# A change to a kernel

A Trainium2 kernel in raw Bass. Each change is traced through the code before it is run; then its result is given, and at the end why.

## The inputs

From the reference program:

~~~python
D_MODEL = 1024
BATCH = 1
SEQ = 1024
DEPTH = 2
CHUNK = 64
N_META = 16
Q_BLOCK = 128
A_HEADS = 4
A_DH = 64
A_DV = 2 * A_DH
A_QK = A_HEADS * 2 * A_DH
A_W = A_HEADS * A_DV
B_HEADS = 8
B_DH = 64
B_W = B_HEADS * B_DH
EVEN_W = A_W + B_W
EVEN_SPLITS = (A_QK, A_QK, A_W, A_W, B_W, B_W, B_W, B_W)
EVEN_IN = 2 * A_QK + 2 * A_W + 4 * B_W
C_HEADS = 8
C_NOPE = 128
C_ROPE = 64
C_DV = 128
C_QK = C_NOPE + C_ROPE
Q_LORA = 512
KV_LORA = 256
C_W = C_HEADS * C_DV
ODD_SPLITS = (Q_LORA, KV_LORA, C_ROPE, C_W)
ODD_IN = Q_LORA + KV_LORA + C_ROPE + C_W
ROPE_THETA = 10000.0
LN_EPS = 1e-5
RMS_EPS = 1e-6
ALPHA = (2.0 * DEPTH) ** 0.25
BETA = (8.0 * DEPTH) ** -0.25
N_EVEN = (DEPTH + 1) // 2
N_ODD = DEPTH // 2
kernel_name = "hybrid_diff_stickbreak_mla_streaming"
_drawn_inputs = setup_inputs
def setup_inputs(seed: int = 0) -> dict:
    key = jax.random.key(seed)
    k = jax.random.split(key, 18)
    n = jax.random.normal
    f32 = jnp.float32
    return {
        "x": n(k[0], (BATCH, SEQ, D_MODEL), f32),
        "meta": n(k[1], (N_META, D_MODEL), f32),
        "ln_g": 1.0 + 0.02 * n(k[2], (DEPTH, D_MODEL), f32),
        "ln_b": 0.02 * n(k[3], (DEPTH, D_MODEL), f32),
        "ev_w_in": n(k[4], (N_EVEN, D_MODEL, EVEN_IN), f32) * D_MODEL ** -0.5,
        "ev_w_out": n(k[5], (N_EVEN, EVEN_W, D_MODEL), f32) * (EVEN_W ** -0.5 * BETA),
        "ev_lam_q1": 0.1 * n(k[6], (N_EVEN, A_DH), f32),
        "ev_lam_k1": 0.1 * n(k[7], (N_EVEN, A_DH), f32),
        "ev_lam_q2": 0.1 * n(k[8], (N_EVEN, A_DH), f32),
        "ev_lam_k2": 0.1 * n(k[9], (N_EVEN, A_DH), f32),
        "ev_subln": 1.0 + 0.02 * n(k[10], (N_EVEN, A_DV), f32),
        "od_w_in": n(k[11], (N_ODD, D_MODEL, ODD_IN), f32) * D_MODEL ** -0.5,
        "od_q_norm": 1.0 + 0.02 * n(k[12], (N_ODD, Q_LORA), f32),
        "od_w_uq": n(k[13], (N_ODD, Q_LORA, C_HEADS * C_QK), f32) * Q_LORA ** -0.5,
        "od_kv_norm": 1.0 + 0.02 * n(k[14], (N_ODD, KV_LORA), f32),
        "od_w_ukv": n(k[15], (N_ODD, KV_LORA, C_HEADS * (C_NOPE + C_DV)), f32) * KV_LORA ** -0.5,
        "od_w_out": n(k[16], (N_ODD, C_W, D_MODEL), f32) * (C_W ** -0.5 * BETA),
    }
def setup_inputs(seed=0):
    import zlib
    import numpy as np
    out = dict(_drawn_inputs(seed))
    spreads = {}
    factors = {'meta': 4.227,
     'ev_lam_q1': 64.0,
     'ev_lam_k1': 6.28,
     'ev_lam_q2': 4.479,
     'ev_lam_k2': 8.0,
     'ev_subln': 8.0,
     'od_q_norm': 8.0,
     'od_w_uq': 2.98,
     'od_kv_norm': 8.0}
    for name, (base, spread) in spreads.items():
        noise = np.random.default_rng([zlib.crc32(name.encode()), seed]).standard_normal(out[name].shape)
        drawn = base * np.exp(spread * noise) if base else spread * noise
        out[name] = jnp.asarray(drawn.astype(out[name].dtype))
    for name, factor in factors.items():
        out[name] = (out[name] * factor).astype(out[name].dtype)
    return out
~~~

## The kernel

This version passes the check below. Parts that the changes do not touch are left out, as marked.

~~~python
import concourse.bass as bass
from concourse import mybir
from collections import namedtuple
from contextlib import ExitStack
import math
import numpy as np
F32 = mybir.dt.float32
F32R = mybir.dt.float32r
BF16 = mybir.dt.bfloat16
ALU = mybir.AluOpType
ACT = mybir.ActivationFunctionType
AX_X = mybir.AxisListType.X
META, SEQ, D = 16, 1024, 1024
TOK = META + SEQ
KD = D // 128
CHUNK = 64
# ... lines 17 to 19 left out
NB = SEQ // 128
A_UNITS, B_UNITS, HEADS = 4, 4, 8
UNITS = A_UNITS + B_UNITS
X_FIRST = {(k0, c0): n for n, (k0, _, c0, _) in enumerate(X_PIECES)}
DH = 64
SCALE64 = DH ** -0.5
SLOPES = [2.0 ** (-8.0 * (h + 1) / A_UNITS) for h in range(A_UNITS)]
# ... lines 27 to 32 left out
NRING = 3
SCORE_BANKS = ((2, 3, 4), (2, 3, 4))
TURN_BANKS = ((5, 6), (5, 6), (5, 6))
META_Q = NB
# ... lines 37 to 45 left out
    return list(CHUNKS)
def query_cols(i):
    return (0, META) if i == META_Q else (META + 128 * i, 128)
# ... lines 49 to 62 stand in the diff
LAT_NORMS = [(kind, c) for kind in ("ncq", "nckv") for c in range(len(CHUNKS))]
LAT_NORM_AT = {s: n for n, s in enumerate(LAT_NORMS)}
NO_HI = ("v0", "vn", "cq", "ckv")
KT_OF = {"q0": KD, "k0": KD, "v0": KD, "g0": KD, "cq": KD, "ckv": KD, "kpe": KD, "g1": KD,
         "kn": KVL_T, "vn": KVL_T, "qn": QL_T, "qr": QL_T}
def proj(kind, u):
    return [("P", kind, u, c) for c in range(len(CHUNKS))]
def between(a, b):
    return [step for pair in zip(a, b) for step in pair]
# ... lines 72 to 85 stand in the diff
P_OWNER = ["pool" if GROUPS[g][1] == "C" else "dve"
           for g, i, slot in TSTEPS]
FIRST_B = min(t for t in range(len(TSTEPS)) if GROUPS[TSTEPS[t][0]][1] == "B")
def kind_of(t):
    return GROUPS[TSTEPS[t][0]][1]
def unit_groups(layer, u):
    return [g for g in range(len(GROUPS)) if GROUPS[g][0] == layer and GROUPS[g][2] == u]
def chunk_of(i):
    q0, _ = query_cols(i)
    return next(c for c, (c0, w) in enumerate(CHUNKS) if q0 + 128 <= c0 + w)
# ... lines 96 to 151 left out
OUT_TILES = [[k for k in order if k < KD - 1] + [KD - 1] for order in WO_ORDER]
EARLY_WO = 4
FILLS = [O_STEPS[:2], O_STEPS[NB + 1:NB + 1 + 2]]
WO_OWNER = [["dve" if k in (1,2,) else "pool" for k in range(KD)], ["dve" if k % 3 == 1 else "pool" for k in range(KD)]]
TABLE_NS = 1283
NEAR = {"pe": 0, "act": 0, "dve": 0, "pool": 0, "sp": 0}
RANK = {"pe": "SXTVp", "act": "TSEYQPW", "dve": "PTSMCYFWO", "pool": "CDGQVWO", "sp": "FLO"}
class Lines:
    def __init__(self, banks, table):
        self.table = table
        self.lines, self.ended, self.turns, self.turned = {}, {}, [], {}
# ... lines 163 to 165 left out
    def put(self, engine, line, step, ns, after=(), tail=0, table=None):
        self.lines.setdefault((engine, line), []).append((step, ns, [k for k in after if k], tail, table))
    def load(self, table):
        return TABLE_NS if table not in (None, self.table) else 0
    def put_turned(self, step, *parts):
        self.turned[step] = parts
# ... lines 172 to 174 left out
        if any(key not in self.ended for key in after):
            return None
        return max([self.free[engine]] + [self.ended[key] + 60 * (key[0] != engine) for key in after])
    def run(self):
        while True:
            best = None
            for engine in RANK:
                heads = []
                for rank, line in enumerate(RANK[engine]):
                    steps = self.lines.get((engine, line))
                    at = self.begins(engine, line, steps[0][2]) if steps else None
# ... lines 186 to 188 left out
                if heads:
                    first = min(heads)[0] + NEAR[engine]
                    at, rank, line = min((h for h in heads if h[0] <= first), key=lambda h: h[1])
# ... lines 192 to 195 left out
            at, engine, line = best
            step, ns, _, tail, table = self.lines[engine, line].pop(0)
# ... lines 198 to 209 left out
def first_tiles(i):
    return (i + 2) // 2
def weave(layer):
    L = Lines(len(TURN_BANKS[layer]), "exp" if layer else None)
    units = range(HEADS if layer else UNITS)
    groups = [g for u in units for g in unit_groups(layer, u)]
# ... lines 216 to 220 left out
        c0, w = CHUNKS[c]
# ... lines 222 to 233 left out
    for n, s in enumerate(s_steps):
        _, t, m, c = s
        g, i, slot = TSTEPS[t]
        _, kind, u, head, _ = GROUPS[g]
        chunks = score_chunks(i)
        w = chunks[c][1]
        after = [freed(s_steps[n - len(banks)])] if n >= len(banks) else []
# ... lines 241 to 259 left out
        if c == len(chunks) - 1 and m == maps_of(kind) - 1:
# ... lines 261 to 263 left out
            elif kind == "C":
                L.put("dve", "C", ("C", t), 260, [("act", ("E", t, 0))], 90)
                cut = META + 128 * first_tiles(i) if slot else 0
                if slot:
                    L.put("pool", "C", ("C", t, 0), 0.84 * cut + 184, [("dve", ("C", t))], 70)
                L.put("pool", "C", ("C", t), 0.84 * (n_all - cut) + 184, [("dve", ("C", t))], 70)
            else:
                L.put("dve", "C", ("C", t), 2.45 * n_all + 50, [("act", s), emptied(g)], 90)
    ring, stored = [], []
    for g in groups:
# ... lines 274 to 296 stand in the diff
        over = ("dve", ("Y", g - 1)) if g > groups[0] else None
# ... lines 298 to 304 stand in the diff
                                            evacuated(("P", "g0", u, max(chunk_of(i) for i in blocks)))], 70)
                if u < UNITS - 1:
                    L.put("sp", "F", y, 65, [("pool", y)], 2500)
                    stored.append(y)
        elif kind == "C":
            L.put("dve", "Y", y, 330, [("pe", ring[-1]), ("sp", ("L", u)) if u else None], 90)
# ... lines 311 to 314 left out
        if kind == "A" and g == unit_groups(0, u)[-1]:
# ... lines 316 to 319 left out
        if kind == "C" and g == unit_groups(1, u)[-1] and u + 1 < HEADS:
# ... lines 321 to 324 left out
    def weight(n):
        kind, u = WEIGHTS[n]
# ... lines 327 to 329 left out
        stored = []
        if kind == "y":
            stored = [("sp", ("Y", unit_groups(layer, UNITS - 2)[-1]))]
# ... lines 333 to 341 left out
    for at, k in enumerate(WO_ORDER[layer]):
# ... lines 343 to 365 left out
    for s in within:
        _, kind, u, c = s
        c0, w = CHUNKS[c]
        before = [read(within[turn[s] - 2])] if turn[s] >= 2 else []
# ... lines 370 to 388 left out
        if kind not in NO_HI:
            wait = []
            if kind == "g0" and c == 0 and u >= 1:
                wait = [("dve", ("P", "rms0", u - 1, 2)) if u - 1 < A_UNITS else ("pool", ("Y", unit_groups(0, u - 1)[-1]))]
# ... lines 393 to 412 left out
        if kind in ("q0", "qr"):
            L.put("pool", "Q", s, 1400 if kind == "q0" else 900, [("dve", s)], 70)
        if kind in ("v0", "vn") and c == 2:
# ... lines 416 to 455 left out
    for layer in range(2):
# ... lines 457 to 522 left out
T_TURN, RING, _t, _r = {}, {}, 0, 0
# ... lines 524 to 526 left out
        T_TURN[_s] = _t
        _t += 1
    if _s[0] == "T":
        T_TURN[_s[1], _s[2]] = _t
# ... lines 531 to 537 left out
T_BANK, T_BEFORE, _had = [], [], {}
# ... lines 539 to 550 left out
STORES = [s for s in ORDER["sp"] if s[0] in ("F", "Y")]
STORE_AT = {s: n for n, s in enumerate(STORES)}
# ... lines 553 to 562 left out
def trunk_kernel(nc, ht, x, meta, w0, wo0, w1, wuq_n, wuq_r, wukv, wo1, lng, lnb, lam, subln,
# ... lines 564 to 568 left out
    with ctx:
        def sem(name):
            return ctx.enter_context(nc.semaphore(name))
        def sb(name, shape, dt, where=ctx):
            return where.enter_context(nc.sbuf_tensor(name, shape, dt))
# ... lines 574 to 578 left out
        eye = sb("eye", [128, 128], F32)
# ... lines 580 to 585 left out
        st = ExitStack()
        kst = sb("kst", [128, 2, 2, TOK], F32R, st)
        ot = sb("ot", [128, TOK], F32, st)
        vtok = sb("vtok", [128, 2, 2, 9, 128], F32R, st)
        qst = sb("qst", [128, 2, 2, TOK], F32R, st)
        vt = sb("vt", [128, TOK], F32, st)
        gate = sb("gate", [128, TOK], F32, st)
        sq = sb("sq", [128, TOK], F32, st)
# ... lines 594 to 600 stand in the diff
        st2 = ExitStack()
        xin = sb("xin", [128, KD, TOK], F32, st2)
        st2.close()
        ring = sb("ring", [128, NRING, 2, 512], F32R, st)
        tb = sb("tb", [128, 2, 2, TOK], F32, st)
        pb = sb("pb", [128, 2, 2, TOK], F32, st)
        st.close()
        st = ExitStack()
# ... lines 609 to 611 left out
        st.close()
        st = ExitStack()
        h1t = sb("h1t", [128, 2, KD, TOK], F32R, st)
        st2 = ExitStack()
        sb("pad_to_res", [128, 2, D], F32, st2)
        res = sb("res", [128, 2, D], F32, st2)
        sb("pad_to_tb", [128, 236 + TOK // 2 + 64], F32, st2)
        xres = sb("xres", [128, 2, D], F32, st2)
        lngb = sb("lngb", [128, 2, D], F32, st2)
        st2.close()
        st2 = ExitStack()
        lraw = sb("lraw", [128, QL_T + KVL_T, TOK], F32, st2)
        gtmp = sb("gtmp", [128, 2, TOK], F32, st2)
        st2.close()
        st.close()
        st = ExitStack()
# ... lines 628 to 637 left out
        kpe = sb("kpe", [128, TOK], F32R, st)
# ... lines 639 to 642 left out
        st = ExitStack()
# ... lines 644 to 649 left out
        bank = [ctx.enter_context(nc.psum_tensor(f"bank{n}", [128, 512], F32)) for n in range(8)]
        PO = bank[7]
        lat = {"ncq": (0, QL_T, 1), "nckv": (QL_T, KVL_T, 1 + QL_T)}
        L0T = dict(ring=ring, pb=pb, vtok=vtok, vt=vt, gate=gate, ot=ot)
        L1T = dict(ring=ring1, pb=pb1, vtok=vtok1, vt=vt1, gate=gate1, ot=ot1)
# ... lines 655 to 660 stand in the diff
        names = """consts const_pool x_in_0 x_in_1 x_in_2 x_in_3 x_in_4 x_in_5 x_in_6 x_in_7 x_hi x_split
            w_raw_0 w_raw_1 w_ready y_split wo_hi wo_split_pool wo_split_dve
            wo_in_0 wo_in_1 wo_in_2 wo_in_3 wo_in_4 wo_in_5 wo_in_6 wo_in_7 proj_done proj_hi proj_evac proj_read rotated rms_log rms_inverse q_copied lat_sq lat_add lat_sum lat_root lat_norm lat_split
            s_done s_free_dve s_free_act max_ready exp_done inverted v_cleared v_stepped y_gated p_ready_dve p_ready_pool
            tr_done tr_hi tr_lo pv_done o_tmp o_evac sq_done unit_done y_stored_0 y_stored_1
# ... lines 666 to 668 left out
        S = {n: sem(n) for n in names}
# ... lines 670 to 677 left out
        def slot(name, n):
            return S[f"{name}_{n % 2}"]
        def arrived(eng, name, n):
            eng.wait_ge(slot(name, n), 16 * (n // 2 + 1))
# ... lines 682 to 685 left out
        lo_hi = lambda ap: ap.bitcast(F32)
# ... lines 687 to 708 left out
        LAST0 = last_turn("g0", UNITS - 1)
        LAST1 = last_turn("qn", HEADS - 1)
        def last_store(layer):
# ... lines 712 to 718 stand in the diff
                while issued[0] <= min(upto, len(WEIGHTS) - 1):
                    n = issued[0]
# ... lines 721 to 732 left out
                    sp.dma_start(dst, src).then_inc(slot("w_raw", n), 16)
                    issued[0] += 1
            def out_weight(layer, k):
                if layer == 0 and k == 0:
                    sp.wait_ge(S["s_done"], S_CHUNK[GROUP_STEPS[unit_groups(0, UNITS - 2)[-1]][-1], 0, 2] + 1)
                if layer == 0 and k == 2:
                    g = unit_groups(0, UNITS - 2)[-1]
                    sp.wait_ge(S["pv_done"], RING[g, len(turns_of(GROUPS[g][4])) - 1] + 1)
# ... lines 741 to 759 left out
            for s in ORDER["sp"]:
# ... lines 761 to 764 left out
                if s[0] == "P":
                    if s == ("P", "cq", 0, 0):
                        sp.wait_ge(S["tr_lo"], T_TURN[("O", 0, NB - 1), 1] + 1)
                        all_arrived(sp, "h_stored", NB)
                        sp.dma_start(ropet[:, :, :], rope).then_inc(S["rope_in"], 16)
                    if s[1] == "g1" and s[3] == len(CHUNKS) - 1:
                        sp.wait_ge(S["proj_evac"], EVAC_AT[s])
                        sp.dma_start(gd[s[2], :, META:TOK], gtmp[:, s[2] % 2, META:TOK]).then_inc(slot("g_stored", s[2]), 16)
                if s in STORE_AT:
# ... lines 774 to 777 left out
                    else:
                        layer, kind, u, head, _ = GROUPS[s[1]]
# ... lines 780 to 785 left out
                    sp.dma_start(dst, src).then_inc(slot("y_stored", STORE_AT[s]), 16)
                if s[0] == "L":
                    if s[1] == 0:
                        all_arrived(sp, "g_stored", HEADS)
                    else:
                        sp.wait_ge(S["o_evac"], unit_groups(1, s[1] - 1)[-1] + 1)
                    sp.dma_start(gate1[:, META:TOK], gd[s[1], :, META:TOK]).then_inc(S["g_loaded"], 16)
# ... lines 793 to 820 left out
        def _(pool):
            step = [0]
# ... lines 823 to 874 left out
            def clear_meta_values(layer):
# ... lines 876 to 882 left out
                    ins = nc.gpsimd.tensor_scalar(bufs(layer)["vtok"][:, :, part, 0, :],
                                                  eye[:, :].unsqueeze(1).to_broadcast([128, 2, 128]), 0.0, 0.0,
                                                  ALU.mult, ALU.mult)
# ... lines 886 to 888 left out
                if layer:
                    pool.wait_ge(S["v_cleared"], 2)
                    one_row = eye[DH:128, DH:DH + NB].unsqueeze(2).to_broadcast([128 - DH, NB, CHUNK])
                    for h in range(2):
                        to = qpe[DH:128, h, 1, META:TOK].rearrange("p (b two c) -> p b two c", two=2, c=CHUNK)
# ... lines 894 to 910 left out
            def copy_queries(s):
# ... lines 912 to 916 left out
                for m in range(2):
                    if kind == "q0":
                        to, from_ = qst[64:128, m, :, cc], qst[0:64, m, :, cc]
                    elif m == 0:
                        to, from_ = qpe[64:128, m, 0, cc], qpe[0:64, m, 0, cc]
                    else:
                        to, from_ = qpe[0:64, m, 0, cc], qpe[64:128, m, 0, cc]
# ... lines 924 to 928 left out
            def hide_keys():
                settled()
                all_arrived(pool, "h_stored", NB)
                one_row = eye[DH:128, DH:DH + NB].unsqueeze(2).to_broadcast([128 - DH, NB, CHUNK])
                to = kpe2[DH:128, META:TOK].rearrange("p (b two c) -> p b two c", two=2, c=CHUNK)
                nc.gpsimd.tensor_scalar(kpe2[DH:128, 0:META], eye[DH:128, 0:META], 0.0, 1.0, ALU.mult, ALU.mult)
                for half in range(2):
                    ins = nc.gpsimd.tensor_scalar(to[:, :, half, :], one_row, MASKED * half, 1.0, ALU.mult, ALU.mult)
                ins.then_inc(S["hide_rows"], 1)
                pool.wait_ge(S["hide_rows"], 1)
            def step_values(u):
# ... lines 940 to 942 left out
                pool.wait_ge(S["tr_done"], T_TURN["VT", 0, u - 1, 2] + 1)
                if u > A_UNITS + 1:
                    pool.wait_ge(S["o_evac"], unit_groups(0, u - 2)[-1] + 1)
# ... lines 946 to 954 left out
                pool.wait_ge(S["v_stepped"], u - A_UNITS + 1)
            def gate_group(g):
                _, _, u, _, blocks = GROUPS[g]
# ... lines 958 to 966 left out
            cleared = [0]
            weighted = [0]
# ... lines 969 to 978 stand in the diff
                        clear_meta_values(1)
                if s[0] == "P" and s[1] in ("q0", "qr"):
                    copy_queries(s)
                if s[0] == "LM" and s[3] == LAT_TILES[s[1]] - 2:
                    (t0, nt, _), (c0, w) = lat[s[1]], CHUNKS[s[2]]
                    tiles, cc = slice(t0, t0 + nt), slice(c0, c0 + w)
                    pool.wait_ge(S["lat_norm"], LAT_NORM_AT[s[1:3]] + 1)
                    split(big[:, 0, tiles, cc], big[:, 1, tiles, cc], lraw[:, tiles, cc]).then_inc(S["lat_split"], 1)
# ... lines 987 to 1006 left out
                if s[0] == "O":
                    layer, b = s[1], s[2]
                    n = O_AT[s]
                    from_ = split_[0]
# ... lines 1011 to 1014 left out
        def p_ready(eng, t, less=0):
            eng.wait_ge(S["p_ready_" + P_OWNER[t]], P_COUNT[t] - less)
        def p_free(eng, g):
            if g >= 2:
                eng.wait_ge(S["tr_done"], LAST_T[g - 2] + 1)
# ... lines 1020 to 1042 stand in the diff
            def split_x():
                for n, (k0, kn, c0, w) in enumerate(X_PIECES):
                    if n == len(X_PIECES) - 2:
# ... lines 1046 to 1048 left out
                    A(big[:, 0, ks, c0:c0 + w], xin[:, ks, c0:c0 + w], ACT.Copy).then_inc(S["x_hi"], 1)
            def square(kind, c, j):
                t0, nt, _ = lat[kind]
                c0, w = CHUNKS[c]
                if c == 0 and j == 0:
                    act.wait_ge(S["proj_evac"], last_evac(*(("cq", QL_T - 1) if kind == "ncq" else ("ckv", KVL_T - 1))))
                    act.wait_ge(S["proj_evac"], last_evac("kpe", 0))
# ... lines 1056 to 1064 left out
            def root(kind, c):
                src = lat_bank(kind, c)[:, 0:CHUNKS[c][1]]
                act.wait_ge(S["lat_sum"], LAT_NORM_AT[kind, c] + 1)
                A(src, src, ACT.Sqrt, bias=eps[:, 0:1], scale=1.0 / (128 * lat[kind][1])).then_inc(S["lat_root"], 1)
            def evacuate(s):
# ... lines 1070 to 1083 left out
                elif kind == "g0":
                    if c == 0 and u >= 1:
                        if u - 1 < A_UNITS:
                            act.wait_ge(S["proj_evac"], last_evac("rms0", u - 1))
                        else:
                            act.wait_ge(S["y_gated"], GATED[unit_groups(0, u - 1)[-1]])
# ... lines 1090 to 1117 left out
            def inverse_root(u):
                act.wait_ge(S["rms_log"], len(CHUNKS) * (u + 1))
                A(sq[:, :], sq[:, :], ACT.Exp, scale=-0.5).then_inc(S["rms_inverse"], 1)
            def out_weight(layer, k):
# ... lines 1122 to 1124 left out
                A(wok[:, 0, k, :], raw_out(layer, k), ACT.Copy).then_inc(S["wo_hi"], 1)
            def turned_v(s):
                _, layer, u, k = s
                if k == 0 and u >= 2:
                    g = unit_groups(layer, u - 2)[-1]
                    act.wait_ge(S["pv_done"], RING[g, len(turns_of(GROUPS[g][4])) - 1] + 1)
                if k == 0 and u == 0:
                    act.wait_ge(S["v_cleared"], layer + 1)
# ... lines 1133 to 1144 stand in the diff
                b = S_CHUNK[t, 0, c]
                act.wait_ge(S["s_done"], b + 1)
                src = bank[S_BANK[b]][0:rows, 0:w]
                A(tb[0:rows, t // 2 % 2, t % 2, c0:c0 + w], src, ACT.Sigmoid, scale=-SCALE64).then_inc(S["s_free_act"], 1)
            def exps(t, m):
                g, i, slot = TSTEPS[t]
                layer, kind, u, head, _ = GROUPS[g]
# ... lines 1152 to 1158 stand in the diff
                        all_arrived(act, "g_stored", HEADS)
                    p_free(act, g)
                act.wait_ge(S["max_ready"], STATS_DONE[t, m])
                if kind == "A":
                    A(tb[0:rows, t % 2, m, 0:n], tb[0:rows, t % 2, m, 0:n], ACT.Exp, bias=st_(6 + m, 7 + m),
                      scale=SLOPES[u], accum_out=st_(8 + m, 9 + m)).then_inc(S["exp_done"], 1)
                    return
                for c, (c0, w) in enumerate(score_chunks(i)):
                    b = S_CHUNK[t, 0, c]
                    A(weights_of(1, slice(0, 128), g, slot, c0, c0 + w), bank[S_BANK[b]][:, 0:w], ACT.Exp, bias=st_(6, 7),
                      scale=SCALE192, accum_out=st_(8 + c, 9 + c)).then_inc(S["s_free_act"], 1)
# ... lines 1170 to 1185 stand in the diff
            def norm_block(s):
                _, layer, b = s
                n = O_AT[s]
                rows = META if b == META_Q else 128
# ... lines 1190 to 1193 left out
            def store_block(s):
# ... lines 1195 to 1204 left out
                act.dma_start(dst[128 * b:128 * b + 128, a:D], (res1 if layer else res)[:, n % 2, a:D])\
                    .then_inc(slot("h_stored", NB * layer + b), 16)
            def turned_h(s):
                b = s[2]
                c0, w = query_cols(b)
                for k in range(2):
                    t = T_TURN[s, k]
                    act.wait_ge(S["tr_done"], t + 1)
                    A(h1t[:, 0, 4 * k:4 * k + 4, c0:c0 + w],
                      bank[T_BANK[t]][:, :].rearrange("p (j c) -> p j c", j=4)[:, :, 0:w], ACT.Copy).then_inc(S["tr_hi"], 1)
# ... lines 1215 to 1218 left out
            for s in ORDER["act"]:
# ... lines 1220 to 1244 left out
                elif s[0] == "SQ":
                    act.wait_ge(S["o_evac"], unit_groups(0, s[1])[-1] + 1)
                    if s[1] >= 1:
                        act.wait_ge(S["unit_done"], s[1])
                    if s[1] == A_UNITS - 1:
                        act.wait_ge(S["tr_done"], T_TURN["VT", 0, A_UNITS, 2] + 1)
# ... lines 1251 to 1264 left out
        def _(dve):
            V = nc.vector
            step = [0]
            def then(ins):
                step[0] += 1
                ins.then_inc(S["dve_step"], 1)
                dve.wait_ge(S["dve_step"], step[0])
            def constants():
                dve.wait_ge(S["consts"], 16 * N_CONSTS)
                for j in range(2):
                    then(V.tensor_tensor_reduce(out=lamv[:, 2 * j, :], in0=lamv[:, 2 * j, :], in1=lamv[:, 2 * j + 1, :],
                                                scale=1.0, scalar=0.0, op0=ALU.mult, op1=ALU.add,
# ... lines 1277 to 1372 left out
            def normalise(kind, c, k):
                t0, nt, _ = lat[kind]
                c0, w = CHUNKS[c]
                dve.wait_ge(S["dve_step"], step[0])
# ... lines 1377 to 1382 left out
            def turned_v(s):
                dve.wait_ge(S["tr_hi"], T_TURN[s] + 1)
                for dst, hi, src in v_parts(s, 1):
                    ins = V.tensor_tensor(dst, src, lo_hi(hi), ALU.subtract)
                ins.then_inc(S["tr_lo"], 1)
            def scores(t, m, c):
                g, i, slot = TSTEPS[t]
# ... lines 1390 to 1396 stand in the diff
                b = S_CHUNK[t, m, c]
                if kind == "C" and c == 0 and t - 4 >= FIRST_C:
                    p_ready(dve, t - 4)
                dve.wait_ge(S["s_done"], b + 1)
                src = bank[S_BANK[b]][0:rows, 0:w]
# ... lines 1402 to 1408 left out
                else:
                    step[0] += 1
                    V.reduce_max(mx, src, AX_X).then_inc(S["dve_step"], 1)
            def maxima(t, m):
                g, i, slot = TSTEPS[t]
# ... lines 1414 to 1420 stand in the diff
                    dve.wait_ge(S["s_free_dve"], S_FREED[S_CHUNK[t, m, n - 1]])
                else:
                    dve.wait_ge(S["dve_step"], step[0])
                nm, mx = st_(6 + m, 7 + m), st_(3 * m, 3 * m + 1)
                factor = SLOPES[u] if kind == "A" else SCALE192
                if n > 1:
                    mx = st_(3 * m, 3 * m + n)
                    V.tensor_tensor_reduce(out=mx, in0=mx, in1=mx, scale=-0.5 * factor, scalar=3.0e38, op0=ALU.add,
                                           op1=ALU.min, accum_out=nm).then_inc(S["max_ready"], 1)
                else:
                    V.tensor_scalar(nm, mx, -factor, None, ALU.mult).then_inc(S["max_ready"], 1)
            def weights(t):
# ... lines 1433 to 1439 stand in the diff
                if kind != "C":
                    p_free(dve, g)
# ... lines 1442 to 1448 left out
                elif kind == "B":
# ... lines 1450 to 1453 left out
                    k0 = TOK - 128 if i == META_Q else TOK - n
# ... lines 1455 to 1461 left out
                    else:
                        V.reciprocal(st_(13, 14), st_(8, 9)).then_inc(S["inverted"], 1)
# ... lines 1464 to 1473 stand in the diff
                c0, w = group_cols(g)
                O = B["ot"]
                if kind == "A":
                    if u >= 1 and g == unit_groups(0, u)[0]:
                        arrived(dve, "y_stored", STORE_AT["F", u - 1])
                    dve.wait_ge(S["pv_done"], RING[g, len(turns_of(blocks)) - 1] + 1)
                    V.tensor_copy(O[:, c0:c0 + w], PO[:, 0:w]).then_inc(S["o_evac"], 1)
                    return
# ... lines 1482 to 1488 stand in the diff
                    rows = slice(DH * head, DH * head + DH)
                    dve.wait_ge(S["o_tmp"], B_GROUPS.index(g) + 1)
                    for i in blocks:
                        q0, rows_ = query_cols(i)
                        at = slice(q0 - c0, q0 - c0 + (META if i == META_Q else 128))
# ... lines 1494 to 1498 left out
                else:
                    dve.wait_ge(S["g_loaded"], 16 * (u + 1))
                    dve.wait_ge(S["pv_done"], RING[g, len(turns_of(blocks)) - 1] + 1)
                    V.tensor_tensor(O[:, c0:c0 + w], PO[:, 0:w], gate1[:, c0:c0 + w], ALU.mult).then_inc(S["o_evac"], 1)
# ... lines 1503 to 1511 left out
            def add_block(s):
# ... lines 1513 to 1522 left out
                if n - (NB + 1) * layer >= 2:
# ... lines 1524 to 1526 left out
                    if layer == 0:
                        dve.wait_ge(S["tr_done"], T_TURN[before, 1] + 1)
# ... lines 1529 to 1548 left out
            def norm_block(s):
# ... lines 1550 to 1561 left out
                cuts = (0, D // 2, D) if n == 2 * NB else (0, D)
# ... lines 1563 to 1566 left out
            def turned_h(s):
                b = s[2]
                c0, w = query_cols(b)
                for k in range(2):
                    t = T_TURN[s, k]
                    dve.wait_ge(S["tr_hi"], t + 1)
                    V.tensor_tensor(h1t[:, 1, 4 * k:4 * k + 4, c0:c0 + w],
                                    bank[T_BANK[t]][:, :].rearrange("p (j c) -> p j c", j=4)[:, :, 0:w],
                                    lo_hi(h1t[:, 0, 4 * k:4 * k + 4, c0:c0 + w]), ALU.subtract).then_inc(S["tr_lo"], 1)
# ... lines 1576 to 1619 left out
        def _(pe):
            mm = nc.tensor.matmul
# ... lines 1622 to 1634 left out
            def project(s):
# ... lines 1636 to 1639 left out
                rhs, k0 = rhs_of(kind)
                if c == 0:
                    pe.wait_ge(S["w_ready"], WEIGHT_AT[kind, u] + 1)
                if kind == "cq" and u == 0:
                    pe.wait_ge(S["tr_lo"], T_TURN[("O", 0, (c0 + w - 1 - META) // 128), 1] + 1)
# ... lines 1645 to 1673 left out
            def turn_v(s):
# ... lines 1675 to 1678 left out
                if layer == 0 and u >= A_UNITS:
                    pe.wait_ge(S["v_stepped"], u - A_UNITS + 1)
# ... lines 1681 to 1683 left out
                    v = bufs(layer)["vt"]
                t = T_TURN[s]
# ... lines 1686 to 1692 stand in the diff
                g, i, slot = TSTEPS[t]
                layer, kind, u, head, _ = GROUPS[g]
# ... lines 1695 to 1707 left out
                if kind == "C":
                    if t == FIRST_C:
                        pe.wait_ge(S["hide_rows"], 2)
                    prods = [(qh[:, a, qc], kh[:, u % 2, b_, c0:c0 + w]) for a, b_ in ((0, 0), (0, 1), (1, 0))]
                    prods += [(qpe[:, u % 2, a, qc], (kpe, kpe2)[a][:, c0:c0 + w]) for a in (0, 1)]
                else:
                    j = m if kind == "A" else head
                    prods = [(qst[:, j, a, qc], kst[:, u % 2, j, c0:c0 + w]) for a in (0, 1)]
                for k, (l, r) in enumerate(prods):
                    ins = mm(dst, l, r, start=(k == 0), stop=(k == len(prods) - 1))
                ins.then_inc(S["s_done"], 1)
            def turn_weights(g, k):
# ... lines 1720 to 1769 stand in the diff
            def out_block(s):
                _, layer, b = s[:3]
# ... lines 1772 to 1775 left out
                elif n in (0, NB + 1):
                    pe.wait_ge(S["proj_evac"], last_evac("qn", HEADS - 1) if layer else last_evac("g0", UNITS - 1))
# ... lines 1778 to 1781 left out
                tiles = OUT_TILES[layer]
                turns = [(half, k) for k in tiles for half in range(2)] if s[:3] in FILLS[layer] else \
# ... lines 1784 to 1798 left out
            def turn_h(s):
# ... lines 1800 to 1803 left out
                if b == META_Q:
                    pe.wait_ge(S["y_gated"], GATED[unit_groups(0, UNITS - 1)[-1]])
                for k in range(2):
                    t = T_TURN[s, k]
                    pe.wait_ge(S["tr_lo"], T_BEFORE[t] + 1)
# ... lines 1809 to 1853 left out
def kernel(**inputs):
# ... lines 1855 to 1858 left out
    def tiles(w):
# ... lines 1860 to 1864 left out
    part = {"A": [0, 512, 1024, 1536], "B": [2048, 2560, 3072, 3584]}
# ... lines 1866 to 1909 left out
~~~

## The check

Each version is built for the chip and then run in the instruction-level simulator with its race detector on. The run must end, and the outputs must be finite and agree with the reference within bounds. A version can fail by a data race, a semaphore race, a deadlock, NaN or inf, wrong values, a read of memory that it has not written, or a refusal by the build. The simulator fills memory that was never written with NaN and refuses most reads of bytes that still belong to an earlier tile.

## Change 1, to the kernel above

~~~diff
--- before.py
+++ after.py
@@ -49,14 +49,15 @@
 def proj_cols(s):
     c0, w = CHUNKS[s[3]]
     return (META, w - META) if s[1] in ("g1", "qn", "qr") and s[3] == 0 else (c0, w)
+def pair_of(blocks):
+    return blocks[-2:]
+def width_of(blocks):
+    return 256 + META * (blocks[0] == META_Q)
 def turns_of(blocks):
-    if blocks == [META_Q]:
-        return [[0]]
     top = blocks[-1] + 1
     return [[0]] + [[a, a + 1] for a in range(1, top, 2)]
 def group_of(layer, b):
-    blocks = [META_Q] if b == META_Q else [b // 2 * 2, b // 2 * 2 + 1]
-    return [g for g in unit_groups(layer, UNITS - 1) if GROUPS[g][4] == blocks][-1]
+    return [g for g in unit_groups(layer, UNITS - 1) if b in GROUPS[g][4]][-1]
 def maps_of(kind):
     return 2 if kind == "A" else 1
 LAT_TILES = {"ncq": QL_T, "nckv": KVL_T}
@@ -72,14 +73,15 @@
 def make_groups():
     groups, tsteps = [], []
     pairs = [[2 * j, 2 * j + 1] for j in range(NB // 2)]
+    firsts = [[META_Q] + pairs[0]] + pairs[1:]
     for u in range(A_UNITS):
-        groups += [(0, "A", u, 0, b) for b in [[META_Q]] + pairs]
+        groups += [(0, "A", u, 0, b) for b in firsts]
     for u in range(A_UNITS, UNITS):
-        groups += [(0, "B", u, m, b) for b in [[META_Q]] + pairs for m in range(2)]
+        groups += [(0, "B", u, m, b) for b in firsts for m in range(2)]
     for u in range(HEADS):
         groups += [(1, "C", u, 0, b) for b in pairs]
     for g, group in enumerate(groups):
-        tsteps += [(g, i, slot) for slot, i in enumerate(group[4])]
+        tsteps += [(g, i, 2 if i == META_Q else i % 2) for i in group[4]]
     return groups, tsteps
 GROUPS, TSTEPS = make_groups()
 GROUP_STEPS = {g: [t for t in range(len(TSTEPS)) if TSTEPS[t][0] == g] for g in range(len(GROUPS))}
@@ -274,23 +276,21 @@
         _, kind, u, head, blocks = GROUPS[g]
         turns = turns_of(blocks)
         for k, tiles in enumerate(turns):
-            n, cols = 0, 0
-            wide = META if blocks == [META_Q] else 256
-            for tile in tiles:
-                n += sum(not (i != META_Q and tile > i + 1) for i in blocks)
-                cols += wide if tile <= blocks[0] + 1 else 128
+            n = sum(tile == 0 if i == META_Q else tile <= i + 1 for tile in tiles for i in blocks)
+            cols = sum(width_of(blocks) if tile == 0 else 256 if tile <= pair_of(blocks)[0] + 1 else 128 for tile in tiles)
             turned_v = ("pe", ("VT", layer, u, 2)) if k == 0 and g == unit_groups(layer, u)[0] else None
             full, part = [made(t) for t in GROUP_STEPS[g]], []
             if kind == "C":
                 full, part = full[:1] + [("pool", ("C", GROUP_STEPS[g][1], 0))], full[1:]
-            late = part if part and any(tile > first_tiles(blocks[1]) for tile in tiles) else []
+            late = part if part and any(tile > first_tiles(blocks[-1]) for tile in tiles) else []
             L.put("pe", "T", ("T", g, k), 109 * n, ([turned_v] + full if k == 0 else []) + late, 170)
             step = ("T", g, k)
             used = ("pe", ring[-NRING]) if len(ring) >= NRING else None
-            L.put_turned(step, ("act", "T", step, 0.86 * cols + 60, [("pe", step), used], 100),
+            L.put_turned(step, ("act", "T", step, (0.86 * cols + 150) * (2 if tiles == [0] and kind != "B" else 1),
+                                [("pe", step), used], 100),
                          ("dve", "T", step, 1.08 * cols + 60, [("act", step)], 90))
             x = ("X", g, k)
-            L.put("pe", "X", x, (2 if kind == "B" else 3) * 0.46 * cols + 20 * n,
+            L.put("pe", "X", x, (1 if tiles == [0] else 2 if kind == "B" else 3) * (0.46 * cols + 10 * len(tiles)),
                   [("dve", ("T", g, k)), ("dve", ("Y", g - 1)) if k == 0 and g > groups[0] else None], 170)
             ring.append(x)
         y = ("Y", g)
@@ -298,7 +298,7 @@
         if kind == "B":
             L.put("act", "Y", y, 300, [("pe", ring[-1]), over], 100)
             L.put("dve", "Y", y, 600, [("act", y), ("sp", ("F", A_UNITS - 1)) if u == A_UNITS else None,
-                                       ("sp", ("Y", g - 9) if u == UNITS - 1 else stored[-2]) if head == 0 and len(stored) > 1
+                                       ("sp", ("Y", g - 7) if u == UNITS - 1 else stored[-2]) if head == 0 and len(stored) > 1
                                        else None], 90)
             if head:
                 L.put("pool", "G", y, 700, [("dve", y), evacuated(("P", "g0", u, min(chunk_of(i) for i in blocks))),
@@ -594,7 +594,7 @@
         st2 = ExitStack()
         lamv = sb("lamv", [128, 4, DH], F32, st2)
         st2.close()
-        otmp = sb("otmp", [64, 256], F32, st)
+        otmp = sb("otmp", [64, 256 + META], F32, st)
         vlast = sb("vlast", [64, 2, 2, NB + 1], F32, st)
         mask = sb("mask", [128, 128], BF16, st)
         distt = sb("distt", [128, TOK], F32, st)
@@ -655,6 +655,9 @@
         def bufs(layer):
             return L1T if layer else L0T
         def weights_of(layer, rows, g, slot, a, b):
+            if layer == 0 and slot == 2:
+                flat = pb[rows, g % 2, :, :].rearrange("p s c -> p (s c)")
+                return flat[:, TOK - META + a:TOK - META + b]
             if layer == 0:
                 return pb[rows, g % 2, slot, a:b]
             return pb1[rows, g % 2, PB_COLS[0] * slot + a:PB_COLS[0] * slot + b]
@@ -712,7 +715,8 @@
             return STORE_AT["Y", unit_groups(layer, UNITS - 2)[-1]]
         def group_cols(g):
             blocks = GROUPS[g][4]
-            return (0, META) if blocks == [META_Q] else (META + 128 * blocks[0], 256)
+            first = META + 128 * pair_of(blocks)[0]
+            return (0, width_of(blocks)) if blocks[0] == META_Q else (first, 256)
         @block.sync
         def _(sp):
             def weights(upto):
@@ -969,10 +973,10 @@
             split_out = [0]
             split_weights(0)
             for s in ORDER["pool"]:
+                if s == ("P", "kpe", 0, 0):
+                    hide_keys()
                 if s == ("P", "v0", 0, 0):
                     clear_meta_values(0)
-                if s == ("P", "kpe", 0, 0):
-                    hide_keys()
                 if s[0] == "W":
                     split_weights(s[1])
                     if s[1] == WEIGHT_AT["qn", 0]:
@@ -1020,23 +1024,31 @@
         def turn_extent(g, k):
             blocks = GROUPS[g][4]
             tiles = turns_of(blocks)[k]
-            if blocks == [META_Q]:
-                return META, META
             if tiles == [0]:
-                return 128, 256
-            return 128, (384 if tiles[-1] == blocks[-1] + 1 else 512)
+                return width_of(blocks)
+            return 384 if tiles[-1] == blocks[-1] + 1 else 512
         def v_parts(s, part):
             _, layer, u, k = s
             tiles = V_TILES[k]
             a, b = tiles[0], tiles[-1] + 1
             src = bank[T_BANK[T_TURN[s]]][:, 0:384].rearrange("p (t d) -> p t d", t=3)
             v = bufs(layer)["vtok"]
-            cuts = [(slice(0, META), 0, 1), (slice(0, 128), 1, 3)] if k == 0 else [(slice(0, 128), 0, 3)]
+            low, mid, high = slice(0, META), slice(32, 32 + META), slice(64, 64 + META)
             if layer == 1 or u < A_UNITS:
-                return [(v[rows, u % 2, part, a + i:a + j, :], v[rows, u % 2, 0, a + i:a + j, :], src[rows, i:j, :])
-                        for rows, i, j in cuts]
-            return [(v[rows, u % 2, m, a + i:a + j, DH * part:DH * part + DH], v[rows, u % 2, m, a + i:a + j, 0:DH],
-                     src[rows, i:j, DH * m:DH * m + DH]) for m in range(2) for rows, i, j in cuts]
+                if k == 0 and part == 0:
+                    return [(v[rows, u % 2, 0, 0, :], None, src[low, 0, :]) for rows in (low, mid)] + \
+                        [(v[:, u % 2, 0, 1:b, :], None, src[:, 1:3, :])]
+                if k == 0:
+                    return [(v[high, u % 2, 0, 0, :], v[low, u % 2, 0, 0, :], src[low, 0, :]),
+                            (v[:, u % 2, 1, 1:b, :], v[:, u % 2, 0, 1:b, :], src[:, 1:3, :])]
+                return [(v[:, u % 2, part, a:b, :], v[:, u % 2, 0, a:b, :], src)]
+            half = slice(DH * part, DH * part + DH)
+            metas = [(v[rows, u % 2, :, 0, half], v[low, u % 2, :, 0, 0:DH],
+                      src[low, 0, :].rearrange("p (m d) -> p m d", m=2)) for rows in (low, mid)]
+            i = 1 if k == 0 else 0
+            return (metas if k == 0 else []) + \
+                [(v[:, u % 2, m, a + i:b, half], v[:, u % 2, m, a + i:b, 0:DH], src[:, i:, DH * m:DH * m + DH])
+                 for m in range(2)]
         @block.scalar
         def _(act):
             A = nc.scalar.activation
@@ -1133,12 +1145,15 @@
                 act.wait_ge(S["tr_done"], T_TURN[s] + 1)
                 for dst, _, src in v_parts(s, 0):
                     ins = A(dst, src, ACT.Copy)
+                if layer == 0 and k == 0 and A_UNITS <= u < A_UNITS + 2:
+                    rows = slice(64, 64 + META)
+                    ins = A(vtok[rows, u % 2, 0, 0, :], bank[T_BANK[T_TURN[s]]][rows, 0:128], ACT.Copy, scale=0.0)
                 ins.then_inc(S["tr_hi"], 1)
             def sigmoids(t, c):
                 g, i, slot = TSTEPS[t]
                 if GROUPS[g][1] != "B":
                     return
-                rows = META if i == META_Q else 128
+                rows = 128
                 c0, w = score_chunks(i)[c]
                 if c == 0:
                     p_ready(act, max(t - 4, FIRST_B - 1))
@@ -1152,7 +1167,7 @@
                 if kind == "B":
                     return
                 n = keys_of(i)
-                rows = META if i == META_Q else 128
+                rows = 128
                 st_ = lambda a, b: stat[0:rows, t % 4, a:b]
                 if kind == "C":
                     if t == FIRST_C:
@@ -1170,16 +1185,23 @@
             def turned_weights(g, k):
                 R = bufs(GROUPS[g][0])["ring"]
                 t, r = T_TURN[g, k], RING[g, k]
-                rows, w = turn_extent(g, k)
+                w = turn_extent(g, k)
                 if r >= NRING:
                     act.wait_ge(S["pv_done"], r - NRING + 1)
                 act.wait_ge(S["tr_done"], t + 1)
-                A(R[0:rows, r % NRING, 0, 0:w], bank[T_BANK[t]][0:rows, 0:w], ACT.Copy).then_inc(S["tr_hi"], 1)
+                src = bank[T_BANK[t]]
+                if k:
+                    A(R[:, r % NRING, 0, 0:w], src[:, 0:w], ACT.Copy).then_inc(S["tr_hi"], 1)
+                    return
+                ins = A(R[0:META, r % NRING, 0, 0:w], src[0:META, 0:w], ACT.Copy)
+                if GROUPS[g][1] != "B":
+                    ins = A(R[64:64 + META, r % NRING, 0, 0:w], src[0:META, 0:w], ACT.Copy)
+                ins.then_inc(S["tr_hi"], 1)
             def output(g):
                 _, kind, _, _, blocks = GROUPS[g]
                 if kind != "B":
                     return
-                w = META if blocks == [META_Q] else 256
+                w = width_of(blocks)
                 act.wait_ge(S["pv_done"], RING[g, len(turns_of(blocks)) - 1] + 1)
                 act.wait_ge(S["o_evac"], g)
                 A(otmp[:, 0:w], PO[64:128, 0:w], ACT.Copy).then_inc(S["o_tmp"], 1)
@@ -1390,7 +1412,7 @@
                 kind = GROUPS[g][1]
                 if kind == "B":
                     return
-                rows = META if i == META_Q else 128
+                rows = 128
                 mx = stat[0:rows, t % 4, 3 * m + c:3 * m + c + 1]
                 chunks = score_chunks(i)
                 c0, w = chunks[c]
@@ -1414,7 +1436,7 @@
                 layer, kind, u, head, _ = GROUPS[g]
                 if kind == "B":
                     return
-                rows = META if i == META_Q else 128
+                rows = 128
                 n = len(score_chunks(i))
                 st_ = lambda a, b: stat[0:rows, t % 4, a:b]
                 if kind == "A":
@@ -1433,7 +1455,7 @@
                 g, i, slot = TSTEPS[t]
                 layer, kind, u, head, _ = GROUPS[g]
                 n = keys_of(i)
-                rows = META if i == META_Q else 128
+                rows = 128
                 st_ = lambda a, b: stat[0:rows, t % 4, a:b]
                 P = weights_of(layer, slice(0, rows), g, slot, 0, n)
                 chunks = score_chunks(i)
@@ -1464,10 +1486,13 @@
             def turned_weights(g, k):
                 R = bufs(GROUPS[g][0])["ring"]
                 t, r = T_TURN[g, k], RING[g, k]
-                rows, w = turn_extent(g, k)
+                w = turn_extent(g, k)
                 dve.wait_ge(S["tr_hi"], t + 1)
-                V.tensor_tensor(R[0:rows, r % NRING, 1, 0:w], bank[T_BANK[t]][0:rows, 0:w],
-                                lo_hi(R[0:rows, r % NRING, 0, 0:w]), ALU.subtract).then_inc(S["tr_lo"], 1)
+                to, from_ = R[:, r % NRING, 1, 0:w], slice(0, 128)
+                if k == 0:
+                    to, from_ = R[32:32 + META, r % NRING, 0, 0:w], slice(0, META)
+                V.tensor_tensor(to, bank[T_BANK[t]][from_, 0:w], lo_hi(R[from_, r % NRING, 0, 0:w]), ALU.subtract)\
+                    .then_inc(S["tr_lo"], 1)
             def output(g):
                 layer, kind, u, head, blocks = GROUPS[g]
                 B = bufs(layer)
@@ -1482,7 +1507,7 @@
                 if kind == "C":
                     arrived(dve, "y_stored", STORE_AT["Y", g - 4] if u == HEADS - 1 else STORE_AT["Y", g] - 2)
                 if kind == "B":
-                    n = STORE_AT["Y", g - 9 - head] + 2 if u == UNITS - 1 else STORE_AT["Y", g + 1 - head]
+                    n = STORE_AT["Y", g - 7 - head] + 2 if u == UNITS - 1 else STORE_AT["Y", g + 1 - head]
                     arrived(dve, "y_stored", n - 2)
                     if g == unit_groups(0, A_UNITS)[0]:
                         arrived(dve, "y_stored", n - 1)
@@ -1686,7 +1711,7 @@
                 if T_BEFORE[t] is not None:
                     pe.wait_ge(S["tr_lo"], T_BEFORE[t] + 1)
                 for j, tile in enumerate(V_TILES[k]):
-                    c0, _ = (0, META) if tile == 0 else (META + 128 * (tile - 1), 128)
+                    c0 = 0 if tile == 0 else META + 128 * (tile - 1)
                     ins = nc.tensor.transpose(bank[T_BANK[t]][:, 128 * j:128 * j + 128], v[:, c0:c0 + 128], eye[:, :])
                 ins.then_inc(S["tr_done"], 1)
             def scores(t, m, c):
@@ -1720,50 +1745,55 @@
                 layer, kind, u, head, blocks = GROUPS[g]
                 t = T_TURN[g, k]
                 if k == 0:
-                    for slot, t_ in enumerate(GROUP_STEPS[g]):
-                        p_ready(pe, t_, int(kind == "C" and slot == 1))
-                if kind == "C" and any(tile > first_tiles(blocks[1]) for tile in turns_of(blocks)[k]):
+                    for t_ in GROUP_STEPS[g]:
+                        p_ready(pe, t_, int(kind == "C" and TSTEPS[t_][2] == 1))
+                if kind == "C" and any(tile > first_tiles(blocks[-1]) for tile in turns_of(blocks)[k]):
                     p_ready(pe, GROUP_STEPS[g][1])
                 if T_BEFORE[t] is not None:
                     pe.wait_ge(S["tr_lo"], T_BEFORE[t] + 1)
                 at = 0
                 for tile in turns_of(blocks)[k]:
-                    for slot, i in enumerate(blocks):
-                        if i != META_Q and tile > i + 1:
+                    for t_ in GROUP_STEPS[g]:
+                        _, i, slot = TSTEPS[t_]
+                        if tile > (0 if i == META_Q else i + 1):
                             continue
-                        rows = META if i == META_Q else 128
-                        k0, wide = (0, META if i == META_Q else 128) if tile == 0 else (META + 128 * (tile - 1), 128)
-                        ins = nc.tensor.transpose(bank[T_BANK[t]][0:wide, at:at + rows],
-                                                  weights_of(layer, slice(0, rows), g, slot, k0, k0 + wide), eye[0:rows, 0:rows])
-                        at += rows
+                        wide = META if i == META_Q else 128
+                        k0 = 0 if tile == 0 else META + 128 * (tile - 1)
+                        from_ = weights_of(layer, slice(0, 128), g, slot, k0, k0 + 128)
+                        ins = nc.tensor.transpose(bank[T_BANK[t]][:, at:at + 128], from_, eye[:, :])
+                        at += wide
                 ins.then_inc(S["tr_done"], 1)
             def product(g, k):
                 layer, kind, u, head, blocks = GROUPS[g]
                 B = bufs(layer)
                 turns = turns_of(blocks)
-                w_all = META if blocks == [META_Q] else 256
+                w_all = width_of(blocks)
                 t, r = T_TURN[g, k], RING[g, k]
                 pe.wait_ge(S["tr_hi"], t + 1)
                 if k == 0 and g >= 1:
                     pe.wait_ge(S["o_evac"], g)
                 if k == 0 and g == unit_groups(layer, u)[0]:
                     pe.wait_ge(S["tr_lo"], T_TURN["VT", layer, u, 2] + 1)
+                v = B["vtok"]
+                if k == 0:
+                    pe.wait_ge(S["tr_lo"], t + 1)
+                    mm(PO[:, 0:w_all], v[:, u % 2, head, 0, :], B["ring"][:, r % NRING, 0, 0:w_all], start=True,
+                       stop=False).then_inc(S["pv_done"], 1)
+                    return
                 for part in (0, 1):
                     if part == 1:
                         pe.wait_ge(S["tr_lo"], t + 1)
                     at = 0
                     for tile in turns[k]:
-                        wide = w_all if (tile == 0 or tile <= blocks[0] + 1) else 128
+                        wide = 256 if tile <= pair_of(blocks)[0] + 1 else 128
                         o0 = w_all - wide
-                        rows = META if blocks == [META_Q] else 128
-                        v = B["vtok"]
                         if kind == "B":
-                            prods = [v[0:rows, u % 2, head, tile, :]]
+                            prods = [v[:, u % 2, head, tile, :]]
                         else:
-                            prods = [v[0:rows, u % 2, a, tile, :] for a in ((0,) if part else (0, 1))]
+                            prods = [v[:, u % 2, a, tile, :] for a in ((0,) if part else (0, 1))]
                         for j, l in enumerate(prods):
-                            ins = mm(PO[:, o0:o0 + wide], l, B["ring"][0:rows, r % NRING, part, at:at + wide],
-                                     start=(k == 0 and tile == turns[0][0] and part == 0 and j == 0),
+                            ins = mm(PO[:, o0:o0 + wide], l, B["ring"][:, r % NRING, part, at:at + wide],
+                                     start=False,
                                      stop=(k == len(turns) - 1 and tile == turns[k][-1] and part == 1))
                         at += wide
                 ins.then_inc(S["pv_done"], 1)
~~~

### Trace

1. The hunks, in order.
- `pair_of`, `width_of`, `turns_of`, `group_of`: the meta block loses its own group; the first group is `[META_Q, 0, 1]`, 272 wide.
- `make_groups`: slot 2 for META_Q.
- `weave`: costs, and `g - 9` becomes `g - 7`.
- `otmp`: `[64, 256]` becomes `[64, 256 + META]`, 64 bytes more per partition.
- `weights_of`: slot 2 is a flat window of `pb`.
- `group_cols`: 272 columns from 0.
- Pool loop: two `if`s swap.
- `turn_extent`, `v_parts`, ACT `turned_v`: meta values packed at partitions 0, 32, 64, plus a zeroing write.
- `rows = 128` for META_Q in sigmoids, exps, scores, maxima, weights.
- ACT and DVE `turned_weights`: for k = 0, ring rows 0:16, 64:80 (high part) and 32:48 (low part).
- DVE `output`: store index `g - 7 - head`.
- PE: 128-wide transposes, one matmul for tile 0.

2. Turns by hand. Group 0 has top 2, so turns are `[[0],[1,2]]`. At k = 0 the transposes land at 0, 16 and 144, each 128 wide, so each later one overwrites the extra columns of the one before; 272 columns result. At k = 1, tile 1 gives blocks 0 and 1 (256) and tile 2 gives block 1 (128): 384, as `turn_extent` says, since tiles[-1] = 2 = blocks[-1] + 1. The product uses o0 = 272 - 256 = 16 for tile 1 and 144 for tile 2. The last group `[6, 7]` has turns 256, 512, 512, 512, 384. The extents agree.

3. Does slot 2 collide in `pb`? Its window begins at flat column 1040 - 16 = 1024. Sixteen meta keys fill 1024:1040, the tail of slot 0, whose block 0 uses only its low columns. The 128-wide transpose also reads slot 1's first 112 columns; `for t_ in GROUP_STEPS[g]: p_ready(...)` waits for those. Only output rows 0:16 matter afterwards. This rests on `keys_of(META_Q)` being META, whose line is left out.

4. Is the packed product algebraically right? For A and C, v rows are hi, hi, lo at 0, 32, 64 and ring rows are Phi, Plo, Phi: the three wanted terms. For B, rows 0 and 32 hold [vhi | vlo] against Phi and Plo: four terms, split over PO halves. Rows 64:80 of v must be zero for B. A's low part left data there in `[.., 0, 0, :]`; the ACT write with `scale=0.0` for u = 4 and 5 clears both buffers, after the `pv_done` wait for u - 2. Head 1 never had those rows written by A, and `clear_meta_values` zeroes its tile 0. That closes.

5. Operand starts are 0, 32 and 64. The DVE subtractions have one PSUM input and one SBUF input, both at partition 0, so the quadrant hang that the Trainium skill describes for two SBUF inputs ("VectorE: DVE Perf Modes") does not arise. The output may start elsewhere.

6. What do the other ring rows hold when the tile-0 matmul reads all 128? Uses r = 0 and r = 2 are k = 0 turns, so slots 0 and 2 have rows never written under the name ring. `xin` begins where `ring` begins and is 33280 bytes against ring's 12288, so finite x values lie there, times zero rows of v. Layer 1's `ring1` lies on left-out lines; its stale bytes cannot be judged here.

7. Do the 128-row reads of score banks see written rows for META_Q? The `qc` and `dst` definitions in PE `scores` are left out and unchanged. Whether they already span 128 queries is not shown.

8. Stores. Unit B now has 8 groups, 4 stores. For u = 7, head 0, `g - 7` is unit 6's same pair, head 1; for head 1, `g - 8` is the same group. For u = 5, first pair, n = 8: `arrived(6)` requires four even stores (0, 2, 4, 6), which covers store 4 that read these columns. The next pair, n = 9, waits for 7, covering 5. Right parity.

9. The swapped Pool `if`s test different steps, so nothing changes.

10. `otmp` growth: which addresses move? In floats from the start of `st`: kst 4160, ot 1040, vtok 4608, qst 4160, vt, gate and sq 1040 each: 17088. Then otmp 256 (now 272), vlast 36, mask 64, distt 1040. These sizes sum to 18484 (now 18500); ring begins at 18488 (now 18504). Ring is 3072 long, so tb begins at 21560 (now 21576).

11. Who depends on that? A later scope lays `h1t` 16640, `pad_to_res` 2048, so `res` is 18688:20736; `pad_to_tb` is 236 + 520 + 64 = 820, so it ends at 21556, and `xres` begins at 21560. That was exactly tb's start and ring's end. The pad did not change, while ring now ends at 21576. So `xres[:, 0, 0:16]` covers ring slot 2, part 1, columns 496:512.

12. Is that piece of ring live late? Layer 0 has 14 turns per A unit and 28 per B unit: 56 + 112 = 168. The last group has r = 163..167. Its k = 1 turn is r = 164, 164 % 3 = 2, width 512. DVE writes the low part up to column 511 and PE reads it in the part-1 matmuls. The following slot-2 turn, r = 167, is only 384 wide.

13. What orders the `xres` load against that read? The load lines are left out. The layout separates `res`, which lies inside ring, from `xres`, which a named pad moves out to tb. Such a pad is needed if the load may start once tb is dead (the last step's weights made) while the ring turns still run. The last step's weights precede r = 164: its turns follow `p_ready`. A load released on tb's last use would then be unordered with the DVE write and PE read of ring at r = 164. A load gated on the last `pv_done` would be safe. `lngb`, 23608:25656, stays inside tb (21576:25736).

14. If the overlap is met, the race detector reports it before values are compared: a DMA write against DVE's write or PE's read of those 64 bytes. Slots, products and stores close on printed lines. The open points are the `xres` wait, the query width in PE `scores`, and `ring1`'s stale rows. The most concrete is the hand-tuned `pad_to_tb` that no longer meets tb's start. The forecast is a data race between the residual load and the last unit's ring, with a pass possible if the unseen load waits for the last product.

Verdict before the run: it fails with a data race (chance of passing: 35 in 100).

### Result

The version read memory that it had not written, or went out of bounds.

~~~text
RuntimeError: Attempt to read data for sbuf tensor ring (id: 29) accessed memory that's potentially conflicting with
  - xin (line 573, 
~~~

## Trying a fix

The message, cut after `(line 573, `, says a read of `ring` (id 29) met bytes that still belong to `xin`. For k = 0, ACT writes ring rows 0:16 and, outside B, 64:80; DVE writes 32:48. `product` then hands all 128 rows to the tile-0 matmul, so rows 16:32, 48:64 and 80:128 of a fresh slot are read unwritten. Step 6 saw this but treated old x values against zero values as harmless. Each row read must be written first. The transposes fill 128 bank rows, so ACT can copy rows 0:64, and the matmul can stop at row 80, or 64 for B; writing 80:96 separately would start off a quadrant. The address slip of steps 10 to 13 is mended too: `pad_to_tb` grows by 16.

~~~diff
--- before.py
+++ after.py
@@ -616,5 +616,5 @@
         sb("pad_to_res", [128, 2, D], F32, st2)
         res = sb("res", [128, 2, D], F32, st2)
-        sb("pad_to_tb", [128, 236 + TOK // 2 + 64], F32, st2)
+        sb("pad_to_tb", [128, 236 + META + TOK // 2 + 64], F32, st2)
         xres = sb("xres", [128, 2, D], F32, st2)
         lngb = sb("lngb", [128, 2, D], F32, st2)
@@ -1194,5 +1194,5 @@
                     A(R[:, r % NRING, 0, 0:w], src[:, 0:w], ACT.Copy).then_inc(S["tr_hi"], 1)
                     return
-                ins = A(R[0:META, r % NRING, 0, 0:w], src[0:META, 0:w], ACT.Copy)
+                ins = A(R[0:64, r % NRING, 0, 0:w], src[0:64, 0:w], ACT.Copy)
                 if GROUPS[g][1] != "B":
                     ins = A(R[64:64 + META, r % NRING, 0, 0:w], src[0:META, 0:w], ACT.Copy)
@@ -1778,5 +1778,6 @@
                 if k == 0:
                     pe.wait_ge(S["tr_lo"], t + 1)
-                    mm(PO[:, 0:w_all], v[:, u % 2, head, 0, :], B["ring"][:, r % NRING, 0, 0:w_all], start=True,
+                    rows = slice(0, 64 if kind == "B" else 64 + META)
+                    mm(PO[:, 0:w_all], v[rows, u % 2, head, 0, :], B["ring"][rows, r % NRING, 0, 0:w_all], start=True,
                        stop=False).then_inc(S["pv_done"], 1)
                     return
~~~

ACT now writes rows 0:64 before DVE replaces 32:48 behind `tr_hi`, and the 64:80 write is disjoint, so every ring row of the matmul is written. Gap rows hold finite weights against zero values. `xres` begins at 21572 again and `lngb` ends at 25672, inside `tb`. The risks are layer 1 lines left out, a reused range behind them, and an order that the new groups changed; those could show a second fault. Chance of passing: 66 in 100.

The patched version passed the check.

The pass confirms that the stale read is gone; the patched version was not run on a chip. The patch cures it: each matmul row is written first. It gives up the 128-row read, which a copy into 64:128 could keep, and leaves B's `scale=0.0` write without a use. That the gap rows meet zero values rests on `clear_meta_values`, which is partly left out. The pad edit guesses at left-out load lines and was not tested alone; "`xres` begins at 21572 again" is wrong: it began at 21560 and now begins at 21576, and what is restored is that it starts where `tb` starts.

## Why change 1 failed

The deciding rule comes from the check: it refuses most reads of bytes that still belong to an earlier tile, this matmul's among them, whatever the other operand holds. Before the change, tile-0 reads used the same row range as the writes, `R[0:rows, ...]` against `B["ring"][0:rows, ...]`.

On a chip the reported read would likely be harmless (not run). Outside the three 16-row bands the tile-0 rows of v are meant to be zero, from `clear_meta_values`, whose printed write multiplies by 0.0. The stale `xin` bytes are finite inputs, and zero times finite adds nothing. Stale bytes under `ring1` in layer 1 are not settled by the printed lines.

The trace in hindsight. Step 6 stood on the fault and then closed layer 0 on values: "finite x values lie there, times zero rows of v". It assumed that the check judges the product, although the stated check refuses the read itself. Comparing `R[0:META, ...]`, `R[64:64 + META, ...]` and `R[32:32 + META, ...]` with `B["ring"][:, ...]` shows it at the first product. Step 14 then said that the products close on printed lines, left layer 0's rows out of its open points and ranked a possible race above this refusal.

The overlap of steps 10 to 13 holds: 18688 + 2048 + 820 = 21556 is where `pad_to_tb` ends and `xres` begins at 21560, while ring ends at 21576. The failing run stopped before it could show a race, so none is established. The patched version does not have the overlap, because its pad is `META` longer. No run shows whether that edit was needed for order.

To carry over. When a read covers more rows than the writes beside it, list the rows that each writer covers before the slot's first use. Zero rows in the other operand do not excuse a read that the checker refuses by ownership, nor one of never-written memory, which the simulator fills with NaN.
